# A change to a kernel

A Trainium2 kernel in raw Bass. Each change is traced through the code before it is run; then its result is given, and at the end why.

## The inputs

From the reference program:

~~~python
D_MODEL = 1024
BATCH = 1
SEQ = 256
DEPTH = 2
DEC_BATCH = 8
DEC_SEQ = 8
PAST_LEN = 2048
PAGE_SIZE = 128
MIX_W = D_MODEL
GROUP_W = MIX_W // 4
HEAD_DIM = 64
N_HEADS = GROUP_W // HEAD_DIM
RWKV_DECAY_RANK = 32
RWKV_ICL_RANK = 32
RWKV_GATE_RANK = 64
RWKV_GN_EPS = 64e-5
RWKV_COLS = 3 * GROUP_W + RWKV_DECAY_RANK + RWKV_ICL_RANK + RWKV_GATE_RANK
CONV_K = 4
RG_BLOCKS = N_HEADS
RG_BLOCK_W = GROUP_W // RG_BLOCKS
RG_C = 8.0
RG_COLS = 2 * GROUP_W
GDN_COLS = 4 * GROUP_W + 2 * N_HEADS
GLA_DK = HEAD_DIM // 2
GLA_GATE_RANK = 16
GLA_TAU = 16.0
GLA_COLS = 2 * N_HEADS * GLA_DK + 2 * GROUP_W + GLA_GATE_RANK
IN_COLS = RWKV_COLS + RG_COLS + GDN_COLS + GLA_COLS
D_FF = ((8 * D_MODEL // 3 + 127) // 128) * 128
CHUNK = 64
NORM_EPS = 1e-6
IN_SPLITS = [RWKV_COLS, RWKV_COLS + RG_COLS, RWKV_COLS + RG_COLS + GDN_COLS]
GDN_SPLITS = [3 * GROUP_W, 4 * GROUP_W, 4 * GROUP_W + N_HEADS]
kernel_name = 'hybrid_rwkv7_rglru_gdn_gla_macaron_step'
F32 = jnp.float32
~~~

The reference program's inputs, by name, type and shape:

~~~text
x_prompt: float32 [1, 256, 1024]
x_sample: float32 [8, 8, 1024]
state_rwkv_shift: float32 [2, 8, 896]
state_rwkv_wkv: float32 [2, 8, 4, 64, 64]
state_rglru_conv: float32 [2, 8, 3, 256]
state_rglru_h: float32 [2, 8, 256]
state_gdn_conv: float32 [2, 8, 3, 768]
state_gdn_S: float32 [2, 8, 4, 64, 64]
state_gla_S: float32 [2, 8, 4, 32, 64]
norm_ffn1: float32 [2, 1024]
ffn1_gate: float32 [2, 1024, 2816]
ffn1_up: float32 [2, 1024, 2816]
ffn1_down: float32 [2, 2816, 1024]
norm_mix: float32 [2, 1024]
w_in: float32 [2, 1024, 3224]
w_out: float32 [2, 1024, 1024]
rwkv_mu: float32 [2, 896]
rwkv_w0: float32 [2, 256]
rwkv_w2: float32 [2, 32, 256]
rwkv_a0: float32 [2, 256]
rwkv_a2: float32 [2, 32, 256]
rwkv_g2: float32 [2, 64, 256]
rwkv_k_k: float32 [2, 256]
rwkv_k_a: float32 [2, 256]
rwkv_r_k: float32 [2, 4, 64]
rwkv_ln_w: float32 [2, 256]
rwkv_ln_b: float32 [2, 256]
rg_conv_w: float32 [2, 4, 256]
rg_conv_b: float32 [2, 256]
rg_wa: float32 [2, 4, 64, 64]
rg_ba: float32 [2, 256]
rg_wx: float32 [2, 4, 64, 64]
rg_bx: float32 [2, 256]
rg_lambda: float32 [2, 256]
gdn_conv_w: float32 [2, 4, 768]
gdn_A_log: float32 [2, 4]
gdn_dt_bias: float32 [2, 4]
gdn_norm_w: float32 [2, 64]
gla_g2: float32 [2, 16, 128]
gla_gb: float32 [2, 128]
gla_norm_w: float32 [2, 64]
norm_ffn2: float32 [2, 1024]
ffn2_gate: float32 [2, 1024, 2816]
ffn2_up: float32 [2, 1024, 2816]
ffn2_down: float32 [2, 2816, 1024]
norm_final: float32 [1024]
~~~

## The kernel

This version passes the check below. Parts that the changes do not touch are left out, as marked.

~~~python
from contextlib import ExitStack
import numpy as np
import concourse.bass as bass
from concourse import mybir
F32, F32R, U32 = mybir.dt.float32, mybir.dt.float32r, mybir.dt.uint32
ACT = mybir.ActivationFunctionType
ALU = mybir.AluOpType
D, DEPTH, SEQ, DECB, DECT = 1024, 2, 256, 8, 8
TOK = SEQ + DECB * DECT
GW, HD, NH, DK = 256, 64, 4, 32
CH = 64
NC = TOK // CH
DEC = NC - 1
FF = 2816
KT, FT = D // 128, FF // 128
# ... lines 16 to 20 left out
RING = 4
FFN_UNITS = 3 * FT
IN_TILES = 26
IN0 = FFN_UNITS
# ... lines 25 to 31 stand in the diff
T_RW, T_GDN, T_SMALL, T_Z, T_GLA, T_GT, T_RG, T_RGG = 0, 7, 13, 14, 16, 20, 22, 24
TILE_COL = ([128 * i for i in range(7)] + [GDN0 + 128 * i for i in range(6)] + [None]
            + [GDN0 + 3 * GW + 128 * i for i in range(2)] + [GLA0 + 128 * i for i in range(6)]
            + [RG0 + 128 * i for i in range(4)])
def columns(spec):
    at, out = 0, {}
# ... lines 38 to 41 left out
PAR, PARN = columns([
    ("n1", 8), ("nm", 8), ("n2", 8), ("mu", 7), ("w0", 2), ("a0", 2), ("kk", 2), ("ka", 2), ("rk", 2),
# ... lines 44 to 46 left out
CST, CSTN = columns([
    ("hones", 128), ("ones", 128), ("tri", 256),
    ("lev", 7 * 64), ("cmask", TOK), ("seqm", 8), ("e6", 1), ("e12", 1), ("gne", 1),
    ("one", 1), ("nf", 8)])
SIN, SINN = columns([("shift", 7 * 8), ("rgc", 2 * 8 * 3), ("h", 2 * 8), ("gc", 6 * 8 * 3)])
SOUT, SOUTN = columns([("shift", 7 * 9), ("rgc", 2 * 9 * 3), ("h", 2 * 9), ("gc", 6 * 9 * 3)])
MST, MSTN = columns([("rw", 2 * NSEQ * 64), ("gdn", 2 * NSEQ * 64), ("gla", NSEQ * 64)])
# ... lines 54 to 68 stand in the diff
    "R0_mm": 2, "R0T": 2, "rR_mm": 5, "gR_mm": 5, "rR": 5,
    "gR": 5, "rU_mm": 5, "gU_mm": 5, "rU": 5, "gU": 5, "rM_mm": 4, "gM_mm": 4, "rM": 8, "gM": 8, "out_mm": 3,
    "yo": 3, "yo_dec": 3, "ysq0": 1, "ysq1": 1, "ysq2": 1, "yrs": 2, "mean_mm": 1, "mean_read": 1, "var_mm": 3, "VM": 6, "dec_mm": 3,
    "dec_decay": 3, "dec_add": 3,
}
V_STEPS, A_STEPS, G_STEPS = 114, 34, 17
class Signal:
    def __init__(self, ctx, nc, name, n=1):
# ... lines 77 to 94 stand in the diff
            return ctx.enter_context(nc.sbuf_tensor(name, shape, dt))
        def signal(name, n=1):
            s = Signal(ctx, nc, name, n)
            signals.append(s)
            return s
        signals = []
        x = sb("x", [128, KT, TOK])
        xh = sb("xh", [128, KT, TOK], F32R)
        xl = sb("xl", [128, KT, TOK], F32R)
        raw = sb("raw", [128, RING, 1024])
        wh = sb("wh", [128, RING, 1024], F32R)
        wl = sb("wl", [128, RING, 1024], F32R)
        pr = sb("pr", [128, PARN])
# ... lines 108 to 115 left out
        with nc.sbuf_tensor("hid_h", [128, FT, TOK], F32R) as hid_h, \
                nc.sbuf_tensor("hid_l", [128, FT, TOK], F32R) as hid_l, \
# ... lines 118 to 120 left out
        ps = ctx.enter_context(nc.psum_tensor("ps", [128, 8, 512], F32))
# ... lines 122 to 124 left out
        def P(name, i=0, n=1):
            return pr[:, PAR[name][0] + i:PAR[name][0] + i + n]
        def C(name, i=0, n=None):
            at, w = CST[name]
            return cs[:, at + i:at + i + (w if n is None else n)]
        PT = "q (p t) -> q p t"
        CP = "q (c p t) -> q c p t"
# ... lines 132 to 136 left out
        gz, eG, kbe, qe = (A(u, 640, PT, p=2) for u in (24, 26, 28, 30))
        KQ = A(32, 1280, "q (c p k t) -> q c p k t", c=NC, p=2, k=2)
# ... lines 139 to 145 left out
        xm = A(60, 7 * TOK, PT, p=7)
        sg, cum, Pinv = (A(u, 640, PT, p=2) for u in (67, 69, 71))
        Pprev, kmod, bPi, kPi, bL, kL, kk = (A(u, 640, PT, p=2) for u in (26, 28, 30, 32, 34, 36, 38))
        ra, rsq, rtm = (A(u, 640, PT, p=2) for u in (52, 54, 56))
        gcp = A(73, 6 * CVP, PT, p=6)
        cq = A(52, 6 * TOK, PT, p=6)
        gsq = A(64, 4 * TOK, PT, p=4)
        Gb, Gd, kd, vb = (A(u, 640, PT, p=2) for u in (62, 78, 74, 76))
        E = A(64, 640, CP, c=NC, p=2)
        EM = A(66, 1280, "q (c p k t) -> q c p k t", c=NC, p=2, k=2)
        kq = A(70, 1280, "q (c p k t) -> q c p k t", c=NC, p=2, k=2)
        Gc = tiny[:, 0:10].rearrange("q (c p) -> q c p", c=NC)
# ... lines 158 to 161 left out
        lB, lE, lkd, ltm = (A(u, 320) for u in (78, 61, 66, 67))
        lqs, lks = [A(62, 320), A(63, 320)], [A(64, 320), A(65, 320)]
# ... lines 164 to 176 left out
        nsq = A(49, 8 * TOK, PT, p=8)
# ... lines 178 to 187 left out
        tri = C("tri").rearrange("q (d k t) -> q d k t", d=2, k=2)
        lev = C("lev").rearrange("q (l t) -> q l t", l=7)
        sel = P("glag", 0, 256).rearrange("q (p m) -> q p m", p=2)
        wrg = [P("wa", 0, 128).rearrange("q (p m) -> q p m", p=2), P("wx", 0, 128).rearrange("q (p m) -> q p m", p=2)]
        half = [slice(0, 64), slice(64, 128)]
        I64 = [lev[half[b], 0, :] for b in range(2)]
        def seqs(v, pad, first=0, n=DECT):
            at = (pad + SEQ) if pad else SEQ
            flat = v[..., at:at + DECB * (DECT + pad)]
            if len(v.shape) == 2:
                return flat.rearrange("q (s t) -> q s t", s=DECB)[:, :, first:first + n]
            return flat.rearrange("q p (s t) -> q p s t", s=DECB)[:, :, :, first:first + n]
        def chunked(v):
            return v.rearrange("q p (c t) -> q c p t", c=NC)
        def splits(layer, first, count, split, eng):
            with eng.Fori(0, count // RING) as i:
                for k in range(RING):
# ... lines 205 to 210 stand in the diff
                ps[:, bank:8, :].rearrange("q b t -> q (b t)")
            return flat[:, lo * w:hi * w].rearrange("q (u t) -> q u t", u=hi - lo)
        DEC_BANK = (6, 4, 3)
# ... lines 214 to 220 stand in the diff
        v_step, a_step, g_step = signal("v_step", V_STEPS), signal("a_step", A_STEPS), signal("g_step", G_STEPS)
        sq_ready, xh_ready, xl_ready, x_new = (signal(n, 24) for n in ("sq_ready", "xh_ready", "xl_ready", "x_new"))
        sum_mm, rstd_ready = signal("sum_mm", 3), signal("rstd_ready", 3)
# ... lines 224 to 230 stand in the diff
            eng.wait_ge(s.sem, value).then_inc(passed.sem, 1)
        def plain(eng, s, value):
            eng.wait_ge(s.sem, value)
# ... lines 234 to 282 stand in the diff
                return pe.matmul(out, b, rh, start=False, stop=stop)
            def wsl(s, k):
                return wh[:, s, k * 128:(k + 1) * 128], wl[:, s, k * 128:(k + 1) * 128]
# ... lines 286 to 307 stand in the diff
            def ffn(layer, f):
                base = f * FFN2
# ... lines 310 to 316 stand in the diff
                        gate_up(i, m)
                on(pe, layer, hl_ready, f * FT + FT - 3)
                on(pe, layer, gu_read, f * FT + FT - 1)
                def down(k, i=0, start=False, stop=False):
                    n = base + 2 * FT + k
                    pe.wait_ge(lo_ready.sem, layer * UNITS + i * RING + n + 1)
                    at = bass.ds(i * RING + k, 1)
                    rh = hid_h[:, at, :].rearrange("q a t -> q (a t)")
                    rl = hid_l[:, at, :].rearrange("q a t -> q (a t)")
# ... lines 326 to 332 stand in the diff
                with pe.Fori(0, (FT - 2) // RING) as i:
                    for k in range(1, 1 + RING):
                        down(k, i)
                down(FT - 1, stop=True)
# ... lines 337 to 344 left out
            def lora(layer):
                on(pe, layer, "lora_in")
                lo = P("lora", 0, 256)
                for rows, bank in ((slice(0, 32), 2), (slice(32, 64), 4), (slice(64, 128), 6)):
                    for p in range(2):
                        ins = pe.matmul(ps[:, bank + p, 0:TOK], lo[rows, p * 128:p * 128 + 128], xm[rows, 6, :], start=True, stop=True)
                    put(ins, "lora_mm")
            def rw_sums(layer):
                on(pe, layer, "sg")
                on(pe, layer, "kk_sq")
# ... lines 355 to 383 left out
            def rw_rows(layer):
# ... lines 385 to 415 left out
            def gdn_rows(layer):
# ... lines 417 to 577 left out
            def head_squares(layer, g):
                on(pe, layer, f"ysq{g}")
                on(pe, layer, "yo_dec", g + 1)
                for p in range(2):
                    ins = pe.matmul(ps[:, 2 * g + p, 0:TOK], C("hones"), ysq[g][:, p, :], start=True, stop=True)
                put(ins, "var_mm")
            def dec_states(layer, g):
# ... lines 585 to 590 left out
                for p in range(2):
                    for b in range(2):
# ... lines 593 to 601 left out
                            ins = pe.matmul(o, gkdt[half[b], DEC, p, :], um, start=True, stop=True)
                        else:
# ... lines 604 to 611 stand in the diff
                    on(pe, layer, in_read, m - 1 if m >= RING + 2 else m - 3)
                    tile_mm(layer, IN0 + m, m % 2)
# ... lines 614 to 624 left out
                gdn_rows(layer)
# ... lines 626 to 661 left out
                for m in range(KT):
                    if m in DEC_BANK:
                        on(pe, layer, "dec_add", DEC_BANK.index(m) + 1)
                    tile_mm(layer, OUT0 + m, m)
# ... lines 666 to 683 stand in the diff
                act.wait_ge(sum_mm.sem, layer * 3 + which + 1)
                st(act.activation(lnt[:], ps[:, 7, 0:TOK], ACT.Ln, bias=C("e6"), scale=1.0 / D))
                st.settle()
                act.activation(rstd[:], lnt[:], ACT.Exp, scale=-0.5).then_inc(rstd_ready.sem, 1)
            def ffn(layer, f):
                base = f * FFN2
                def gate(m, i):
                    t = layer * 2 * FT + f * FT + i * 2 + m
                    split_hi(layer, base + RING + 2 * m, i)
                    act.wait_ge(gs_ready.sem, t + 1)
                    act.activation(gus[:, m, :], gus[:, m, :], ACT.Silu).then_inc(sil_ready.sem, 1)
                    split_hi(layer, base + RING + 2 * m + 1, i)
                    act.wait_ge(act_ready.sem, t + 1)
                    at = bass.ds(i * 2 + m, 1)
                    act.activation(hid_h[:, at, :].rearrange("q a t -> q (a t)"), gus[:, m, :], ACT.Copy).then_inc(hh_ready.sem, 1)
# ... lines 699 to 718 stand in the diff
                norm_split(layer, 1, "nm")
                rms(layer, 1)
                for m in range(9):
                    split_hi(layer, IN0 + RING + m)
                on(act, layer, "xm")
                st(act.activation(xm[0:32, 6, :], xm[0:32, 6, :], ACT.Tanh))
                say(act.activation(xm[64:128, 6, :], xm[64:128, 6, :], ACT.Sigmoid), "lora_in")
                for m in range(9, 13):
                    split_hi(layer, IN0 + RING + m)
                on(act, layer, "lora_mm", 1)
                for p in range(2):
                    say(act.activation(sg[:, p, :], ps[:, 2 + p, 0:TOK], ACT.Sigmoid, bias=P("w0", p)), "sg")
                on(act, layer, "lora_mm", 2)
                on(act, layer, "shift_kept")
                for p in range(2):
                    say(act.activation(ra[:, p, :], ps[:, 4 + p, 0:TOK], ACT.Sigmoid, bias=P("a0", p)), "ra")
                on(act, layer, "lora_mm", 3)
                for p in range(2):
                    say(act.activation(rw_g[:, p, :], ps[:, 6 + p, 0:TOK], ACT.Copy), "rw_gc")
                for m in range(13, 17):
                    split_hi(layer, IN0 + RING + m)
# ... lines 740 to 873 left out
                st(act.activation(ysq[0][:], ps[:, 0:2, 0:TOK], ACT.Ln, bias=C("gne"), scale=1.0 / HD))
                on(act, layer, "var_mm", 3)
                st(act.activation(ysq_12[:], ps[:, 2:6, 0:TOK], ACT.Ln, bias=C("e6"), scale=1.0 / HD))
                st.settle()
                say(act.activation(ysq[0][:], ysq[0][:], ACT.Exp, scale=-0.5), "yrs")
                say(act.activation(ysq_12[:], ysq_12[:], ACT.Exp, scale=-0.5), "yrs")
                for g, k0 in ((0, 0), (1, 4), (2, 6)):
                    on(act, layer, "o_ready", g + 2)
                    say(act.activation(xh[:, k0:k0 + 2, :], yo[g][:], ACT.Copy), "o_hi")
                for m in range(26, 26 + KT):
                    split_hi(layer, IN0 + RING + m)
                for name in ("shift_kept", "gc_kept", "rgc_kept", "rg_kept"):
                    on(act, layer, name)
                act.dma_start(sout[bass.ds(layer, 1), :, :].rearrange("a q n -> (a q) n"), so[:]).then_inc(state_out.sem, 16)
                on(act, layer, "dec_add")
                for name in ("rM", "gM", "lS"):
                    on(act, layer, name)
# ... lines 891 to 901 stand in the diff
            act.wait_ge(a_step.sem, DEPTH * A_STEPS + 1)
            act.activation(rstd[:], lnt[:], ACT.Exp, scale=-0.5).then_inc(rstd_ready.sem, 1)
            act.wait_ge(state_out.sem, DEPTH * 32)
        @block.vector
        def _(ve):
# ... lines 907 to 925 stand in the diff
                apart(ve, rstd_ready, rstd_ready.upto(layer, 2 * f + 1))
                def gate(m, i):
                    t = layer * 2 * FT + f * FT + i * 2 + m
                    ve.wait_ge(unit_used.sem, layer * UNITS + i * RING + base + 2 * m + 2)
                    tt(gus[:, m, :], ps[:, 2 * m, 0:TOK], rstd[:], ALU.mult).then_inc(gs_ready.sem, 1)
                    tt(gus[:, 2 + m, :], ps[:, 2 * m + 1, 0:TOK], rstd[:], ALU.mult).then_inc(gu_read.sem, 1)
                    split_lo(layer, base + RING + 2 * m, i)
# ... lines 933 to 935 left out
                    split_lo(layer, base + RING + 2 * m + 1, i)
                    ve.wait_ge(hh_ready.sem, t + 1)
                    at = bass.ds(i * 2 + m, 1)
                    tt(hid_l[:, at, :].rearrange("q a t -> q (a t)"), gus[:, m, :],
                       hid_h[:, at, :].rearrange("q a t -> q (a t)").bitcast(F32), ALU.subtract).then_inc(hl_ready.sem, 1)
# ... lines 941 to 949 stand in the diff
                def evac(m):
                    ve.wait_ge(unit_used.sem, layer * UNITS + IN0 + m + 1)
                    src = ps[:, m if m < RING else m % 2, 0:TOK]
                    padded = {T_RW: (rwp, 1), T_GDN: (gcp, 3), T_RG: (rgp, 3)}
                    for t0, n in ((T_RW, 7), (T_GDN, 6), (T_RG, 2)):
                        if t0 <= m < t0 + n:
                            buf, pad = padded[t0]
                            st(tt(buf[:, m - t0, pad:pad + SEQ], src[:, 0:SEQ], rstd[:, 0:SEQ], ALU.mult))
                            st(tt(seqs(buf[:, m - t0, :], pad, pad), src[:, SEQ:].rearrange("q (s t) -> q s t", s=DECB),
                                  rstd[:, SEQ:].rearrange("q (s t) -> q s t", s=DECB), ALU.mult), in_read)
                            break
                    else:
                        dst = small if m == T_SMALL else gz[:, m - T_Z, :] if T_Z <= m < T_GLA else \
                            gla[:, m - T_GLA, :] if m < T_GT else gt[:, m - T_GT, :] if m < T_RG else rgg[:, m - T_RGG, :]
                        st(tt(dst, src, rstd[:], ALU.mult), in_read)
                    split_lo(layer, IN0 + RING + m)
                def rw_mix():
                    on(ve, layer, "pads")
                    st.settle()
                    st(tt(xm[:, :, 0:SEQ], rwp[:, :, 0:SEQ], rwp[:, :, 1:1 + SEQ], ALU.subtract))
                    st(tt(seqs(xm, 0), seqs(rwp, 1, 0), seqs(rwp, 1, 1), ALU.subtract))
# ... lines 971 to 1015 left out
                def conv(dst, src, tiles, w, name, bias=None, these=None):
# ... lines 1017 to 1053 left out
                def gdn_keys():
# ... lines 1055 to 1065 left out
                    say(ve.tensor_copy(Gc, ps[:, 4, 0:10].rearrange("q (c p) -> q c p", c=NC)), "Gc")
# ... lines 1067 to 1125 left out
                def gla_chain():
# ... lines 1127 to 1129 left out
                    for c in range(DEC):
                        dst = chain_l[:, c + 1, :] if c + 1 < DEC else Mgla[:, 0, :]
# ... lines 1132 to 1147 left out
                def rg_scan():
# ... lines 1149 to 1161 left out
                    first = seqs(rgb, 0, 0, 1).rearrange("q p s t -> q p (s t)")
                    st(tt(first, first, rgt[:, :, 0:DECB], ALU.add))
# ... lines 1164 to 1166 left out
                    for p in range(2):
                        say(ve.tensor_tensor_scan(ri[:, p, :], rga[:, p, :], rgb[:, p, :], 0.0, ALU.mult, ALU.add), "rg_h")
                    st.settle()
                    on(ve, layer, "gates")
                    say(tt(rr[:], ri[:], rgg[:], ALU.mult), "o_ready")
                def o_low(k, src, g):
                    on(ve, layer, "o_hi", g)
                    say(tt(xl[:, k:k + 2, :], src, xh[:, k:k + 2, :].bitcast(F32), ALU.subtract), "o_lo")
# ... lines 1175 to 1177 left out
                        f"XY{g}")
                def inverse(g, l):
# ... lines 1180 to 1185 stand in the diff
                        on(ve, layer, f"inv_mm{g}", 2 * l)
                        say(tt(y_, y_, banks(2 * g, (0, blocks(l))), ALU.subtract), f"XY{g}")
                    if l < 5:
                        turn(g, blocks(l))
                def recurrences():
                    for c in range(NC):
                        on(ve, layer, "gR_mm", c + 1)
                        say(tt(RR[1][:, c], bvt[:, c], ps[:, 1, 0:128].rearrange("q (p t) -> q p t", p=2), ALU.subtract), "gR")
                        on(ve, layer, "gU_mm", c + 1)
# ... lines 1195 to 1198 left out
                        for g, (M, D_) in enumerate(((Mrw, rP), (Mgdn, eG))):
                            on(ve, layer, ("rM_mm", "gM_mm")[g], c + 1)
                            for p in range(2):
                                dst = chain_of[g][:, c + 1, p, :] if c + 1 < DEC else M[:, p, 0, :]
                                say(stt(dst, chain_of[g][:, c, p, :], D_[:, p, t:t + 1], ps[:, 6 + g, p * 64:p * 64 + 64], ALU.mult, ALU.add),
# ... lines 1204 to 1212 left out
                def finish(g):
# ... lines 1214 to 1217 left out
                    if g == 0:
                        for p in range(2):
                            st(ts(y[:, p, :], y[:, p, :], P("lnw", p), P("lnb", p), ALU.mult, ALU.add))
                        st.settle()
                        st(tt(y[:], y[:], rw_bonus[:], ALU.add))
                        st.settle()
                        say(tt(y[:], y[:], rw_g[:], ALU.mult), "o_ready")
                    else:
                        say(stt(y[:], y[:], P("gnw" if g == 1 else "glw"), (gz if g == 1 else gt)[:], ALU.mult, ALU.mult), "o_ready")
                def dec_add(g):
# ... lines 1228 to 1230 left out
                    if g < 2:
                        M = (Mrw, Mgdn)[g]
                        v = M[:, :, 1:, :].rearrange("q p s v -> q p (s v)")
                        say(tt(v, v, ps[:, b0:b0 + 2, :], ALU.add), "dec_add")
# ... lines 1235 to 1244 stand in the diff
                ve.wait_ge(unit_used.sem, layer * UNITS + IN0)
                work = {8: [rw_mix], 12: [rw_decay], 13: [rw_keys], 16: [rw_scaled], 20: [rw_masks],
# ... lines 1247 to 1255 left out
                gdn_keys()
# ... lines 1257 to 1299 left out
                for m in range(IN_TILES, IN_TILES + KT):
                    split_lo(layer, IN0 + RING + m)
# ... lines 1302 to 1315 stand in the diff
                def kept(buf, pad, name, dims):
                    n = pad
# ... lines 1318 to 1321 left out
                apart(gp, state_in, layer * 32 + 32)
                for buf, pad, name, dims in ((rwp, 1, "shift", 7), (gcp, 3, "gc", 6), (rgp, 3, "rgc", 2)):
                    st(gp.memset(buf[:, :, 0:pad], 0.0))
                    src = si[:, SIN[name][0]:SIN[name][0] + SIN[name][1]].rearrange("q (k s t) -> q k s t", k=dims, s=DECB)
                    ins = gp.tensor_copy(seqs(buf, pad, 0, pad), src)
                    say(ins, "pads") if dims == 2 else st(ins)
                say(gp.memset(chain[:], 0.0), "chain_zero")
                on(gp, layer, in_read, 7)
                say(kept(rwp, 1, "shift", 7), "shift_kept")
                on(gp, layer, "kkraw")
                on(gp, layer, "xm")
                say(gp.tensor_tensor(rsq[:], kk[:], kk[:], ALU.mult), "kk_sq")
                on(gp, layer, "rb")
                on(gp, layer, "rw_P")
                say(gp.tensor_tensor(bPi[:], ra[:], Pinv[:], ALU.mult), "bPi")
# ... lines 1337 to 1367 left out
                say(gp.tensor_copy(kq[:, :, :, 1, :], chunked(cq[:, 0:2, :])), "kq_q")
# ... lines 1369 to 1374 left out
                        say(gp.tensor_tensor(EM[:].rearrange("q c p k t -> q (c p) k t")[:, lo:lo + n, j, :], e_, m_, ALU.mult), "EM")
# ... lines 1376 to 1400 left out
                for g in range(3):
# ... lines 1402 to 1411 left out
                    for j, (dst, src) in enumerate(srcs):
                        for p in range(2):
                            ins = gp.tensor_tensor(dst[:, p], src[:, DEC, p, :].unsqueeze(1).broadcast_to([128, DECB, 64]), sm, ALU.mult)
                            say(ins, "VM") if j == len(srcs) - 1 else st(ins)
                    on(gp, layer, "out_mm", g + 1)
                    if g < 2:
                        for p in range(2):
                            v = (Mrw, Mgdn)[g][:, p, 1:, :]
                            d_ = seqs((rP, eG)[g][:, p, :], 0)[:, :, DECT - 1:DECT].broadcast_to([128, DECB, 64])
                            ins = gp.tensor_tensor(v, v, d_, ALU.mult)
                            say(ins, "dec_decay") if p else st(ins)
                    else:
                        v = Mgla[:, 1:, :]
# ... lines 1425 to 1432 stand in the diff
    shapes = {"xT": [128, KT, TOK], "wts": [DEPTH * UNITS, 128, 1024], "par": [DEPTH, 128, PARN], "cst": [128, CSTN],
              "sin": [DEPTH, 128, SINN], "mst": [DEPTH, 128, MSTN]}
    args = [nc.dram_tensor(n, shapes[n], F32, kind="ExternalInput").ap() for n in INS]
    args += [nc.dram_tensor(n, s, F32, kind="ExternalOutput").ap() for n, s in OUTS.items()]
    program(nc, *args)
def constants(norm_final):
    c = np.zeros((128, CSTN), np.float32)
    def put(name, a):
        at, n = CST[name]
# ... lines 1442 to 1445 left out
    put("ones", np.ones((128, 128)))
# ... lines 1447 to 1459 left out
    at, n = CST["nf"]
    c[:, at:at + n] = norm_final.reshape(KT, 128).T
    return c
def tiles(a):
    return np.moveaxis(a.reshape(*a.shape[:-1], -1, 128), -1, -2)
def lay_out(i):
    i = {k: np.asarray(v) for k, v in i.items()}
    L = DEPTH
    x = np.concatenate([i["x_prompt"][0], i["x_sample"].reshape(-1, D)])
    xT = x.T.reshape(KT, 128, TOK).transpose(1, 0, 2)
    def cols(w):
        return w.reshape(KT, 128, -1, 128).transpose(2, 1, 0, 3).reshape(-1, 128, 1024)
    wts = []
# ... lines 1473 to 1478 left out
        for m, at in enumerate(TILE_COL):
# ... lines 1480 to 1482 left out
        for at, src, n in ((0, b0, NH), (32, b0 + NH, NH), (64, GLA_GD, 16)):
            tw[:, T_SMALL * 128 + at:T_SMALL * 128 + at + n] = w[:, src:src + n]
        wts += ffn(1) + [cols(tw), cols(i["w_out"][l])] + ffn(2)
    wts = np.concatenate(wts)
    par = np.zeros((L, 128, PARN), np.float32)
    def put(name, a):
        at, n = PAR[name]
# ... lines 1490 to 1504 left out
        at = PAR["glag"][0] + 64 * h
# ... lines 1506 to 1517 left out
        at, n = MST[name]
# ... lines 1519 to 1522 left out
    return dict(xT=xT, wts=wts, par=par, cst=constants(i["norm_final"]), sin=sin, mst=mst)
def take_back(r):
    y = r["yT"].transpose(1, 0, 2).reshape(D, TOK).T
    L = DEPTH
    so, mo = r["sout"], r["mout"]
    def small_of(name, k, n):
        at, w = SOUT[name]
# ... lines 1530 to 1532 left out
        at, w = MST[name]
# ... lines 1534 to 1548 left out
~~~

## The check

Each version is built for the chip and then run in the instruction-level simulator with its race detector on. The run must end, and the outputs must be finite and agree with the reference within bounds. A version can fail by a data race, a semaphore race, a deadlock, NaN or inf, wrong values, a read of memory that it has not written, or a refusal by the build. The simulator fills memory that was never written with NaN and refuses most reads of bytes that still belong to an earlier tile.

## Change 1, to the kernel above

~~~diff
--- before.py
+++ after.py
@@ -25,7 +25,7 @@
 OUT0 = IN0 + IN_TILES
 FFN2 = OUT0 + KT
 UNITS = FFN2 + FFN_UNITS
-assert FFN2 % RING == 0 and (2 * FT) % RING == 0
+assert (2 * FT) % RING == 0
 RW_COLS, RG_COLS, GDN_COLS = 3 * GW + 128, 2 * GW, 4 * GW + 2 * NH
 RG0, GDN0, GLA0 = RW_COLS, RW_COLS + RG_COLS, RW_COLS + RG_COLS + GDN_COLS
 GLA_GD = GLA0 + 2 * NH * DK + 2 * GW
@@ -54,15 +54,14 @@
 RWP = 1 + SEQ + DECB * (1 + DECT)
 CVP = 3 + SEQ + DECB * (3 + DECT)
 MIX_SIGNALS = {
-    "pads": 1, "chain_zero": 1, "xm": 7, "lora_in": 1, "lora_mm": 3, "sg": 2, "ra": 2,
-    "rw_gc": 2, "shift_kept": 1, "kkraw": 2, "kk_sq": 1, "rkr": 2, "kk_sum": 1, "rk_sum": 1, "cum": 2, "prev": 1,
+    "padded": ("pads", "chain_zero"), "xm": 7, "lora_in": 1, "lora_mm": 3, "sg": 2, "ra": 2,
+    "rw_gc": 2, "shift_kept": 1, "kkraw": 2, "kk_sq": 1, "rkr": 2, "head_sums": ("kk_sum", "rk_sum", "gdn_sum"), "cum": 2, "prev": 1,
     "rw_P": 1, "kk_rn": 1, "rb": 1, "rw_ops": 1, "kPi": 1, "bPi": 1, "bonus": 1, "kbL": 4,
     "rw_pairs": 2, "rw_pairs_read": 6,
-    "rw_rows_mm": 3, "rw_rows": 1, "conv": 6, "cq": 1,
-    "gates": 1, "beta": 1, "gsq": 1, "sp_dt": 1, "gdn_sum": 1, "gdn_rn": 1, "gcum": 1, "Gb_mm": 1, "Gb": 2,
-    "eG": 1, "bb_mm": 1, "Gc_mm": 1, "Gc": 1, "gq": 1, "kq": 1, "kq_q": 1, "vb": 1, "Gdiff": 1, "E": 1, "Glast": 1,
-    "eGd": 1, "kd": 1, "EM": 4, "KQ_mm": 1, "KQ": 3, "gdn_rows_mm": 2, "gdn_rows": 1, "gc_kept": 1,
-    "gla_z": 1, "gla_ab": 1, "gla_q": 1, "gla_min": 1, "gla_ln": 1, "At_zero": 1, "lD": 6, "lE": 6, "lqs": 6,
+    "rw_rows_mm": 3, "rw_rows": 1, "conv": 6, "gdn_act": ("cq", "gsq", "beta", "sp_dt", "gdn_rn"),
+    "gates": 1, "gcum": 1, "gdn_spread": ("Gb_mm", "bb_mm", "Gc_mm"), "Gb": 2, "eG": 1,
+    "gdn_keys": ("gq", "kq", "vb", "Gc", "Gdiff", "Glast", "kd"), "kq_q": 1, "E": 1, "eGd": 1, "EM": 4, "KQ_mm": 1, "KQ": 3, "gdn_rows_mm": 2, "gdn_rows": 1, "gc_kept": 1,
+    "gla_z": 1, "gla_log": ("gla_ab", "gla_ln"), "gla_in": ("gla_q", "gla_min"), "At_zero": 1, "lD": 6, "lE": 6, "lqs": 6,
     "lks": 6, "gla_lev": 7, "gla_take": 14, "lBl": 1, "leB": 1, "lkd": 1, "gla_rows_mm": 2, "gla_rows": 1,
     "xc": 2, "rg_mm": 2, "rg_gates": 4, "sp_lam": 1, "rg_y": 2, "rg_a": 1, "rg_b2": 1, "rg_b": 1, "rg_h": 2,
     "rg_kept": 1, "rgc_kept": 1, "lS_mm": 1, "lS": 4, "o_ready": 4, "o_hi": 4, "o_lo": 4, "LB0": 6, "LB1": 6, "inv_mm0": 10, "inv_mm1": 10, "XY0": 11, "XY1": 11, "T0": 5, "T1": 5,
@@ -77,18 +76,27 @@
         self.sem, self.n, self.given, self.name = ctx.enter_context(nc.semaphore(name)), n, 0, name
     def upto(self, layer, k=None):
         return layer * self.n + (self.n if k is None else k)
+    def one_more(self):
+        self.given += 1
+        return self, self.given
+class Stage:
+    def __init__(self, whole, at):
+        self.sem, self.whole, self.at = whole.sem, whole, at
+    def upto(self, layer, k=None):
+        return self.whole.upto(layer, self.at)
+    def one_more(self):
+        assert self.whole.given % self.whole.n + 1 == self.at, (self.whole.name, self.at)
+        return self.whole.one_more()
 class Steps:
     def __init__(self, eng, own, layer, wait):
         self.eng, self.own, self.layer, self.last, self.wait = eng, own, layer, None, wait
     def __call__(self, ins, sig=None):
         sig = sig or self.own
         ins.then_inc(sig.sem, 1)
-        sig.given += 1
-        self.last = (sig, sig.given)
+        self.last = sig.one_more()
         return ins
     def settle(self):
-        sig, k = self.last
-        self.wait(self.eng, sig, sig.upto(self.layer, k))
+        self.wait(self.eng, *self.last)
 def program(nc, xT, wts, par, cst, sin, mst, yT, sout, mout):
     with ExitStack() as ctx:
         def sb(name, shape, dt=F32):
@@ -205,6 +213,8 @@
                     split(layer, first + k, i)
             for k in range(count // RING * RING, count):
                 split(layer, first + k)
+        def slot(layer, n):
+            return (layer * UNITS + n) % RING
         def banks(bank, runs, w=64):
             lo, hi = runs
             flat = ps[:, bank:bank + 3, :].rearrange("q b t -> q (b t)") if bank <= 5 else \
@@ -214,7 +224,9 @@
         def blocks(level):
             return 10 if level <= 2 else 8
         raw_in = [signal(f"raw_in{s}") for s in range(RING)]
+        x_in = [signal(f"x_in{s}") for s in range(4)]
         const_in, y_out = signal("const_in"), signal("y_out")
+        norms_in = signal("norms_in")
         par_in, state_in, state_out = (signal(n) for n in ("par_in", "state_in", "state_out"))
         hi_ready, lo_ready = signal("hi_ready", UNITS), signal("lo_ready", UNITS)
         unit_used = signal("unit_used", UNITS)
@@ -224,7 +236,13 @@
         gs_ready, gu_read, sil_ready, act_ready, hh_ready, hl_ready = (
             signal(n, 2 * FT) for n in ("gs_ready", "gu_read", "sil_ready", "act_ready", "hh_ready", "hl_ready"))
         in_read = signal("in_read", IN_TILES)
-        S = {name: signal(name, n) for name, n in MIX_SIGNALS.items()}
+        S = {}
+        for name, n in MIX_SIGNALS.items():
+            if isinstance(n, tuple):
+                whole = signal(name, len(n))
+                S.update({part: Stage(whole, k + 1) for k, part in enumerate(n)})
+            else:
+                S[name] = signal(name, n)
         passed = signal("passed")
         OWN_WAITS = (mybir.EngineType.PE, mybir.EngineType.Pool)
         def apart(eng, s, value):
@@ -234,49 +252,53 @@
         def on(eng, layer, s, k=None):
             s = S[s] if isinstance(s, str) else s
             apart(eng, s, s.upto(layer, k)) if eng.engine in OWN_WAITS else eng.wait_ge(s.sem, s.upto(layer, k))
-        def per_slot(s):
-            return len(range(s, UNITS, RING))
         def raw_landed(eng, layer, n, i):
-            s = n % RING
-            eng.wait_ge(raw_in[s].sem, (layer * per_slot(s) + i + n // RING + 1) * 16)
+            eng.wait_ge(raw_in[slot(layer, n)].sem, ((layer * UNITS + n) // RING + i + 1) * 16)
         def slot_free(eng, layer, n, i):
-            if n >= RING:
+            if layer * UNITS + n >= RING:
                 eng.wait_ge(unit_used.sem, layer * UNITS + i * RING + n - RING + 1)
         block = ctx.enter_context(nc.Block())
         @block.sync
         def _(sp):
+            def load(unit, i=0):
+                s = unit % RING
+                sp.dma_start(raw[:, s, :], wts[bass.ds(i * RING + unit, 1), :, :].rearrange("n p c -> (n p) c")) \
+                    .then_inc(raw_in[s].sem, 16)
+            def load_x(s):
+                sp.dma_start(x[:, 2 * s:2 * s + 2, :], xT[:, 2 * s:2 * s + 2, :]).then_inc(x_in[s].sem, 16)
+            def stream(first, end):
+                with sp.Fori(0, (end - first) // RING) as i:
+                    for u in range(first, first + RING):
+                        sp.wait_ge(lo_ready.sem, i * RING + u - RING + 1)
+                        load(u, i)
+                for u in range(first + (end - first) // RING * RING, end):
+                    sp.wait_ge(lo_ready.sem, u - RING + 1)
+                    load(u)
+            load(0)
+            load_x(0)
+            load(1)
+            for s in range(1, 4):
+                load_x(s)
+            load(2)
+            load(3)
             sp.dma_start(cs[:], cst).then_inc(const_in.sem, 16)
-            sp.dma_start(x[:], xT).then_inc(const_in.sem, 16)
-            def load(layer, n, i=0):
-                s = n % RING
-                unit = layer * UNITS + i * RING + n
-                sp.dma_start(raw[:, s, :], wts[bass.ds(unit, 1), :, :].rearrange("n p c -> (n p) c")) \
-                    .then_inc(raw_in[s].sem, 16)
-            with sp.Fori(0, DEPTH) as layer:
-                for n in range(RING):
-                    load(layer, n)
-                held = (OUT0 + RING) // RING - 1
-                assert (OUT0 + RING) % RING == 0
-                for lo, hi in ((0, held), (held, UNITS // RING - 1)):
-                    if lo:
-                        apart(sp, S["rU_mm"], S["rU_mm"].upto(layer))
-                        apart(sp, S["gU_mm"], S["gU_mm"].upto(layer))
-                    with sp.Fori(lo, hi) as i:
-                        for n in range(RING, 2 * RING):
-                            sp.wait_ge(lo_ready.sem, layer * UNITS + i * RING + n - RING + 1)
-                            load(layer, n, i)
-                for n in range(UNITS // RING * RING, UNITS):
-                    sp.wait_ge(lo_ready.sem, layer * UNITS + n - RING + 1)
-                    load(layer, n)
-                apart(sp, lo_ready, layer * UNITS + UNITS)
-            sp.wait_ge(x_new.sem, DEPTH * 24 + KT)
-            sp.dma_start(yT, x[:]).then_inc(y_out.sem, 16)
-            sp.wait_ge(y_out.sem, 16)
+            done = RING
+            for layer in range(DEPTH):
+                held = layer * UNITS + OUT0 + RING
+                stream(done, held)
+                apart(sp, S["rU_mm"], S["rU_mm"].upto(layer))
+                apart(sp, S["gU_mm"], S["gU_mm"].upto(layer))
+                done = held
+            stream(done, DEPTH * UNITS)
+            for s in range(4):
+                sp.wait_ge(x_new.sem, DEPTH * 24 + 2 * s + 2)
+                sp.dma_start(yT[:, 2 * s:2 * s + 2, :], x[:, 2 * s:2 * s + 2, :]).then_inc(y_out.sem, 16)
+            sp.wait_ge(y_out.sem, 64)
         @block.tensor
         def _(pe):
             def put(ins, name):
                 ins.then_inc(S[name].sem, 1)
-                S[name].given += 1
+                S[name].one_more()
             def three(out, a, b, rh, rl, start, stop):
                 pe.matmul(out, a, rh, start=start, stop=False)
                 pe.matmul(out, a, rl, start=False, stop=False)
@@ -286,22 +308,22 @@
             def tile_mm(layer, n, bank, i=0):
                 pe.wait_ge(lo_ready.sem, layer * UNITS + i * RING + n + 1)
                 for k in range(KT):
-                    ins = three(ps[:, bank, 0:TOK], *wsl(n % RING, k), xh[:, k, :], xl[:, k, :], k == 0, k == KT - 1)
+                    ins = three(ps[:, bank, 0:TOK], *wsl(slot(layer, n), k), xh[:, k, :], xl[:, k, :], k == 0, k == KT - 1)
                 ins.then_inc(unit_used.sem, 1)
             def norm_sums(layer, which):
                 for k in range(KT):
                     pe.wait_ge(sq_ready.sem, layer * 24 + which * KT + k + 1)
                     ins = pe.matmul(ps[:, 7, 0:TOK], C("ones"), nsq[:, k, :], start=(k == 0), stop=(k == KT - 1))
                 ins.then_inc(sum_mm.sem, 1)
-            def first_tiles(layer, base, which):
+            def first_tiles(layer, base, which, tiles=range(RING), sums=True):
                 for k in range(KT):
-                    if k == KT - 2:
+                    if k == KT - 2 and sums:
                         norm_sums(layer, which)
                     pe.wait_ge(xl_ready.sem, layer * 24 + which * KT + k + 1)
-                    for m in range(RING):
+                    for m in tiles:
                         if k == 0:
                             pe.wait_ge(lo_ready.sem, layer * UNITS + base + m + 1)
-                        s = (base + m) % RING
+                        s = slot(layer, base + m)
                         ins = three(ps[:, m, 0:TOK], *wsl(s, k), xh[:, k, :], xl[:, k, :], k == 0, k == KT - 1)
                         if k == KT - 1:
                             ins.then_inc(unit_used.sem, 1)
@@ -310,7 +332,12 @@
                 def gate_up(i, m):
                     tile_mm(layer, base + 2 * m, 2 * m, i)
                     tile_mm(layer, base + 2 * m + 1, 2 * m + 1, i)
-                first_tiles(layer, base, 2 * f)
+                if layer == 0 and f == 0:
+                    first_tiles(layer, base, 0, range(0, 2), sums=False)
+                    pe.wait_ge(const_in.sem, 16)
+                    first_tiles(layer, base, 0, range(2, RING))
+                else:
+                    first_tiles(layer, base, 2 * f)
                 with pe.Fori(1, FT // 2) as i:
                     for m in range(2):
                         pe.wait_ge(gu_read.sem, layer * 2 * FT + f * FT + i * 2 + m - 1)
@@ -326,7 +353,7 @@
                     for m in (0, 1, 4, 5, 6, 7, 2, 3):
                         if start and m == 2:
                             on(pe, layer, gu_read, (f + 1) * FT)
-                        ins = three(ps[:, m, 0:TOK], *wsl(n % RING, m), rh, rl, start, stop)
+                        ins = three(ps[:, m, 0:TOK], *wsl(slot(layer, n), m), rh, rl, start, stop)
                     ins.then_inc(unit_used.sem, 1)
                 down(0, start=True)
                 on(pe, layer, hl_ready, (f + 1) * FT)
@@ -604,8 +631,7 @@
                             ins = pe.matmul(ps[r, b0, :], lkt[half[b], DEC, p, :], vm, start=True, stop=True)
                 put(ins, "dec_mm")
             after_tile = {11: [lora], 15: [rw_sums], 19: [rw_products], 22: [rw_rows]}
-            pe.wait_ge(const_in.sem, 32)
-            with pe.Fori(0, DEPTH) as layer:
+            for layer in range(DEPTH):
                 ffn(layer, 0)
                 first_tiles(layer, IN0, 1)
                 for m in range(RING, IN_TILES):
@@ -666,18 +692,29 @@
                 ffn(layer, 1)
             for k in range(KT):
                 pe.wait_ge(sq_ready.sem, DEPTH * 24 + k + 1)
-                ins = pe.matmul(ps[:, 7, 0:TOK], C("ones"), nsq[:, k, :], start=(k == 0), stop=(k == KT - 1))
+                ins = pe.matmul(ps[:, 7, 0:TOK], C("ones"), nsq[:, (k - 1) % KT, :], start=(k == 0), stop=(k == KT - 1))
             ins.then_inc(sum_mm.sem, 1)
         @block.scalar
         def _(act):
             def split_hi(layer, n, i=0):
                 raw_landed(act, layer, n, i)
                 slot_free(act, layer, n, i)
-                act.activation(wh[:, n % RING, :], raw[:, n % RING, :], ACT.Copy).then_inc(hi_ready.sem, 1)
+                s = slot(layer, n)
+                act.activation(wh[:, s, :], raw[:, s, :], ACT.Copy).then_inc(hi_ready.sem, 1)
+            def first_split():
+                for n in range(2):
+                    split_hi(0, n)
+                act.wait_ge(norms_in.sem, 16)
+                for k in range(KT):
+                    act.wait_ge(x_in[k // 2].sem, 16)
+                    act.activation(xh[:, k, :], x[:, k, :], ACT.Copy, scale=P("n1", k)).then_inc(xh_ready.sem, 1)
+                for n in range(2, RING):
+                    split_hi(0, n)
+                for k in range(KT):
+                    act.activation(nsq[:, k, :], x[:, k, :], ACT.Square).then_inc(sq_ready.sem, 1)
             def norm_split(layer, which, name):
                 for k in range(KT):
-                    if which:
-                        act.wait_ge(x_new.sem, layer * 24 + (which - 1) * KT + k + 1)
+                    act.wait_ge(x_new.sem, layer * 24 + (which - 1) * KT + k + 1)
                     act.activation(xh[:, k, :], x[:, k, :], ACT.Copy, scale=P(name, k)).then_inc(xh_ready.sem, 1)
                     act.activation(nsq[:, k, :], x[:, k, :], ACT.Square).then_inc(sq_ready.sem, 1)
             def rms(layer, which):
@@ -699,20 +736,25 @@
                 with act.Fori(0, FT // 2) as i:
                     for m in range(2):
                         gate(m, i)
-                splits(layer, base + 2 * FT + RING, min(FT, UNITS - RING - base - 2 * FT), split_hi, act)
-            with act.Fori(0, DEPTH) as layer:
+                splits(layer, base + 2 * FT + RING, min(FT, (DEPTH - layer) * UNITS - RING - base - 2 * FT), split_hi, act)
+            for layer in range(DEPTH):
                 st = Steps(act, a_step, layer, plain)
                 def say(ins, name):
                     return st(ins, S[name])
-                def fetch(dst, src, sem):
-                    act.dma_start(dst, src[bass.ds(layer, 1), :, :].rearrange("a q n -> (a q) n")).then_inc(sem.sem, 16)
-                fetch(pr[:], par, par_in)
-                for n in range(RING):
-                    split_hi(layer, n)
-                act.wait_ge(const_in.sem, 32)
+                def fetch(dst, src, sem, of=layer):
+                    act.dma_start(dst, src[bass.ds(of, 1), :, :].rearrange("a q n -> (a q) n")).then_inc(sem.sem, 16)
+                if layer == 0:
+                    act.dma_start(pr[:, 0:8], par[0, :, 0:8]).then_inc(norms_in.sem, 16)
+                    act.dma_start(pr[:, 8:], par[0, :, 8:]).then_inc(par_in.sem, 16)
+                    first_split()
+                    act.wait_ge(const_in.sem, 16)
+                else:
+                    act.wait_ge(par_in.sem, layer * 16 + 16)
+                    norm_split(layer, 0, "n1")
+                rms(layer, 0)
                 act.wait_ge(par_in.sem, layer * 16 + 16)
-                norm_split(layer, 0, "n1")
-                rms(layer, 0)
+                if layer:
+                    act.wait_ge(state_out.sem, layer * 32)
                 fetch(si[:], sin, state_in)
                 fetch(ms[:], mst, state_in)
                 ffn(layer, 0)
@@ -891,11 +933,12 @@
                 act.dma_start(mout[bass.ds(layer, 1), :, :].rearrange("a q n -> (a q) n"), ms[:]).then_inc(state_out.sem, 16)
                 norm_split(layer, 2, "n2")
                 rms(layer, 2)
+                on(act, layer, xl_ready)
+                if layer + 1 < DEPTH:
+                    fetch(pr[:], par, par_in, layer + 1)
                 ffn(layer, 1)
-                on(act, layer, x_new)
-                on(act, layer, xl_ready)
-                act.wait_ge(state_out.sem, layer * 32 + 32)
-            for k in range(KT):
+            for n, k in enumerate((KT - 1, *range(KT - 1))):
+                act.wait_ge(x_new.sem, DEPTH * 24 - KT + n + 1)
                 act.activation(nsq[:, k, :], x[:, k, :], ACT.Square).then_inc(sq_ready.sem, 1)
             act.wait_ge(sum_mm.sem, DEPTH * 3 + 1)
             act.activation(lnt[:], ps[:, 7, 0:TOK], ACT.Ln, bias=C("e6"), scale=1.0 / D).then_inc(a_step.sem, 1)
@@ -907,19 +950,19 @@
             tt, ts, stt = ve.tensor_tensor, ve.tensor_scalar, ve.scalar_tensor_tensor
             def split_lo(layer, n, i=0):
                 ve.wait_ge(hi_ready.sem, layer * UNITS + i * RING + n + 1)
-                s = n % RING
+                s = slot(layer, n)
                 tt(wl[:, s, :], raw[:, s, :], wh[:, s, :].bitcast(F32), ALU.subtract).then_inc(lo_ready.sem, 1)
             def norm_low(layer, which, name, scale=None):
                 def add(k):
                     stt(x[:, k, :], ps[:, k, 0:TOK], scale, x[:, k, :], ALU.mult, ALU.add).then_inc(x_new.sem, 1)
                 ahead = RING
-                if which:
+                if scale:
                     for k in range(ahead):
                         add(k)
                 for k in range(KT):
                     ve.wait_ge(xh_ready.sem, layer * 24 + which * KT + k + 1)
                     stt(xl[:, k, :], x[:, k, :], P(name, k), xh[:, k, :].bitcast(F32), ALU.mult, ALU.subtract).then_inc(xl_ready.sem, 1)
-                    if which and k + ahead < KT:
+                    if scale and k + ahead < KT:
                         add(k + ahead)
             def ffn(layer, f):
                 base = f * FFN2
@@ -941,9 +984,9 @@
                 with ve.Fori(0, FT // 2) as i:
                     for m in range(2):
                         gate(m, i)
-                splits(layer, base + 2 * FT + RING, min(FT, UNITS - RING - base - 2 * FT), split_lo, ve)
+                splits(layer, base + 2 * FT + RING, min(FT, (DEPTH - layer) * UNITS - RING - base - 2 * FT), split_lo, ve)
                 ve.wait_ge(unit_used.sem, layer * UNITS + base + FFN_UNITS)
-            with ve.Fori(0, DEPTH) as layer:
+            for layer in range(DEPTH):
                 st = Steps(ve, v_step, layer, plain)
                 def say(ins, name):
                     return st(ins, S[name])
@@ -1180,6 +1223,7 @@
                     y_ = Y[g][:, 0:blocks(l), :]
                     if l == 0:
                         on(ve, layer, f"LB{g}", 1)
+                        ve.wait_ge(lo_ready.sem, layer * UNITS + OUT0 + RING)
                         eye = lev[:, 0, :].unsqueeze(1).broadcast_to([128, 10, CH])
                         say(tt(y_, eye, LB[g][:], ALU.subtract), f"XY{g}")
                     else:
@@ -1235,10 +1279,15 @@
                     else:
                         v = Mgla[:, 1:, :].rearrange("q s v -> q (s v)")
                         say(tt(v, v, ps[:, b0, :], ALU.add), "dec_add")
-                for n in range(RING):
-                    split_lo(layer, n)
-                ve.wait_ge(const_in.sem, 32)
-                norm_low(layer, 0, "n1")
+                if layer == 0:
+                    for n in range(2):
+                        split_lo(layer, n)
+                    norm_low(layer, 0, "n1")
+                    for n in range(2, RING):
+                        split_lo(layer, n)
+                    ve.wait_ge(const_in.sem, 16)
+                else:
+                    norm_low(layer, 0, "n1", 0.5)
                 ffn(layer, 0)
                 norm_low(layer, 1, "nm", 0.5)
                 on(ve, layer, rstd_ready, 2)
@@ -1302,14 +1351,14 @@
                 ve.wait_ge(unit_used.sem, layer * UNITS + FFN2)
                 norm_low(layer, 2, "n2", 1.0)
                 ffn(layer, 1)
-                for k in range(KT):
-                    stt(x[:, k, :], ps[:, k, 0:TOK], 0.5, x[:, k, :], ALU.mult, ALU.add).then_inc(x_new.sem, 1)
+            for k in (KT - 1, *range(KT - 1)):
+                stt(x[:, k, :], ps[:, k, 0:TOK], 0.5, x[:, k, :], ALU.mult, ALU.add).then_inc(x_new.sem, 1)
             ve.wait_ge(rstd_ready.sem, DEPTH * 3 + 1)
             for k in range(KT):
                 stt(x[:, k, :], x[:, k, :], C("nf", k, 1), rstd[:], ALU.mult, ALU.mult).then_inc(x_new.sem, 1)
         @block.gpsimd
         def _(gp):
-            with gp.Fori(0, DEPTH) as layer:
+            for layer in range(DEPTH):
                 st = Steps(gp, g_step, layer, apart)
                 def say(ins, name):
                     return st(ins, S[name])
@@ -1425,8 +1474,8 @@
                         d_ = seqs(lB, 0)[:, :, DECT - 1:DECT].broadcast_to([128, DECB, 64])
                         say(gp.tensor_tensor(v, v, d_, ALU.mult), "dec_decay")
                 apart(gp, state_out, layer * 32 + 32)
-        for s in [v_step, a_step, g_step, in_read] + list(S.values()):
-            assert s.given == s.n, (s.name, s.given)
+        for s in [v_step, a_step, g_step, in_read] + [s.whole if isinstance(s, Stage) else s for s in S.values()]:
+            assert s.given == s.n * DEPTH, (s.name, s.given)
 INS = ("xT", "wts", "par", "cst", "sin", "mst")
 OUTS = {"yT": [128, KT, TOK], "sout": [DEPTH, 128, SOUTN], "mout": [DEPTH, 128, MSTN]}
 def declare(nc):
~~~

### Trace

1. Hunks in order.
- The assert on `FFN2` goes.
- `MIX_SIGNALS` groups some names as tuples. `Stage` maps a name to one count of a shared semaphore, and `Steps` keeps global counts.
- `slot(layer, n)` is added.
- `x_in[0..3]` and `norms_in` are added, and `S` is built with stages.
- `raw_landed` and `slot_free` count globally.
- The sync engine gets `load`, `load_x` and `stream`; the output goes out in four parts.
- PE uses `slot`, splits the first tiles of layer 0, and its layer loop is Python.
- The final sums read `nsq[:, (k - 1) % KT, :]`.
- ACT gets `first_split`, an early `pr` fetch and a moved `state_out` wait.
- VE folds the 0.5 add of layer 0 into `norm_low` of layer 1, adds a `lo_ready` wait in `inverse`, and rotates the last adds.
- GpSimd unrolls, and the assert becomes `s.n * DEPTH`.

2. Constants: FT=22, FFN_UNITS=66, IN0=66, OUT0=92, FFN2=100, UNITS=166. 166 mod 4 is 2, so layer 1 slots shift by two. Does every weight access use the shift? `split_hi`, `split_lo`, `tile_mm`, `first_tiles` and `down` all call `slot(layer, ...)`. The `i*RING` term never changes a slot. `raw_landed` for unit u waits (u//4+1)*16 on slot u%4: unit 166 gives slot 2, 42*16, and slot 2 has received units 2, 6, ..., 166, which is 42 loads. Counts agree.

3. Does `stream` cover all units once? Units 0 to 3 are loaded by hand. `stream(4, 96)` makes 23 trips: the first loads 4..7 after `lo_ready` 1..4, the last loads 92..95. `stream(96, 262)` is 166 units: 41 trips reach 259, and the tail loads 260 and 261. `stream(262, 332)` makes 17 trips to 329, then 330 and 331. Each load waits until `split_lo` of unit u-4 is done, which itself waited for the hi split, so raw reuse is ordered. The hold on `rU_mm` and `gU_mm` stands at 96 and 262, the same place relative to each layer.

4. Splits across the layer edge. `gate` covers base+4 to base+47. Then `splits(base+48, min(22, ...))`: layer 0, f=1 gives min(22, 332-4-100-44=184)=22, units 148..169, so the first four of layer 1 are included. Layer 1, f=1 gives min(22, 18)=18, units 314..331. Total 332. `slot_free` for unit 169 waits `unit_used` 166, the last down of layer 0, which needs only `lo_ready` 166. No cycle.

5. Startup. Sync issues unit 0, x part 0, unit 1, the other x parts, units 2 and 3, then `cs`; nothing waits. ACT: hi 0 and 1, `norms_in`, eight xh with `x_in[k // 2]`, hi 2 and 3, eight squares. VE: lo 0 and 1, eight xl, lo 2 and 3, `const_in`. PE: tiles 0 and 1 on xl 1..8, then `const_in`, then tiles 2 and 3 with sums at k=6. Can PE and VE block each other? VE needs only ACT and the `const_in` DMA here, ACT needs only DMAs, so no. `unit_used` still rises 1, 2, 3, 4. `C("ones")` is read after `const_in`, which now has one DMA of 16.

6. Who orders VE's reads of x and `P("n1")` in layer 0? `ve.wait_ge(xh_ready.sem, ...)`, raised by ACT after `norms_in` and `x_in`. "n1" is first in `PAR`, columns 0 to 8, so the split DMA matches. The rest of pr: ACT waits `par_in` 16 before fetching si and ms, and later reads by others follow ACT's or GpSimd's `state_in` signals. Each in-flight load has its own semaphore, as the DMA page of the Trainium skill advises; `y_out` is shared by four DMAs but only 64 is waited for.

7. x_new counts. Layer 0 gives 8 in which=1 and 8 in which=2, 16 in all. Layer 1 `norm_low(layer, 0, "n1", 0.5)` gives 17..24; ACT's `norm_split(1, 0)` waits 24-8+k+1 = 17+k. Then 25..32 and 33..40. The final adds are 41..48, ACT waits 48-8+n+1, and the output waits 50, 52, 54, 56. All match.

8. PSUM at the seam. VE leaves layer 0 `ffn` after `unit_used` 166, then adds banks 0..3 before xl[0]; PE restarts banks 0..3 only on `xl_ready` 25. Bank 7 is restarted by `norm_sums` after `xl_ready` of k=5, and `add(7)` precedes xl[4] in VE's FIFO. At the end, could the sum hit bank 7 before `add(7)` reads it? The first add is k=7, its count 41 frees ACT's square of 7, and PE's first matmul reads `nsq[:, 7, :]` after `sq_ready` 49. That rotation closes the conflict, and the remaining order 0..6 matches on all three engines.

9. Early pr fetch. ACT waits `on(act, layer, xl_ready)`, count 24 for layer 0, so VE has finished reading "n2" and ACT's own xh reads have completed through `xh_ready`. Mixer reads of pr lie before `norm_low(layer, 2)` and the out tiles. `ffn(layer, 1)` prints no read of P. Layer 1 waits `par_in` 32 before using "n1", and VE reads it after `xh_ready`.

10. State buffers. Layer 1's si and ms loads come after `state_out` 32. GpSimd ends layer 0 with the same wait before layer 1's `kept`; VE's mixer work follows "pads". ACT's last line still waits for 64.

11. Stages. The build-time assert `given % n + 1 == at` is evaluated per engine trace, not in run order, so a group spread over two engines would fail to build. Printed members: `pads` then `chain_zero` are both GpSimd, in order; `Gc` is VE. The `_mm` and `_sum` names look like PE products and the others look grouped by engine. The orders inside `gdn_act`, `gdn_keys`, `gla_log` and `gla_in` lie in omitted lines. Nothing printed contradicts them. `upto` ignores k for stages, which only matters if k is given; no printed call does so.

12. Step counts: `one_more` returns the global count, and `settle` waits on it directly; under the unrolled loop this equals layer*n+k. The final wait `DEPTH * A_STEPS + 1` is unaffected. Semaphores: five are added, seventeen saved.

13. The new `ve.wait_ge(lo_ready.sem, layer * UNITS + OUT0 + RING)` in `inverse`: is 96 reachable before it? `evac(m)` splits unit 70+m, so after m=25 VE has issued unit 95. The call site of `inverse` is omitted. A call from `work` before m=25 would make VE wait on its own later instruction; `gdn_keys()` and `recurrences` material stand after the loop, so a later call is the natural reading.

14. Weighing: no printed line gives a fault. The riskiest new access is the pr overwrite during `ffn(layer, 1)`, closed by `on(act, layer, xl_ready)`. Residual doubts are the omitted stage orders and the omitted `inverse` call. The forecast is a pass.

Verdict before the run: it passes the check (chance of passing: 82 in 100).

### Result

The version passed the check. It also gave the right result on a Trainium2 chip.

## Why change 1 passed

A near version failed with a data race:

~~~text
PsumBankConflict: PSUM bank conflict (core 0): PE WRITE(ps) and the earlier DVE READ(ps) both use PSUM bank 7, partitions 0-31, and nothing orders them: the earlier instruction is DVE instruction #1350 and engine PE is only synchronized with DVE instructions through #1343.
Prior Instruction I-9540 : DVE TensorScalarPtr out=[dt.float32@x_set+2240:[[2560, 128], [1, 320]]] in=[dt.float32@ps_set+3584:[[4096, 128], [1, 320]], 0.5, dt.float32@x_set+2240:[[2560, 128], [1, 320]]] op0=AluOpType.mult reverse0=False op1=AluOpType.add reverse1=False apply_transpose=False is_tensor_scalar_addr=False is_scalar_tensor_tensor=True is_tensor_tensor_scan=False negate_second_output=False  update:S[x_new]++1
[cut]
~~~

From that version to this one:

~~~diff
--- before.py
+++ after.py
@@ -693,5 +693,5 @@
             for k in range(KT):
                 pe.wait_ge(sq_ready.sem, DEPTH * 24 + k + 1)
-                ins = pe.matmul(ps[:, 7, 0:TOK], C("ones"), nsq[:, k, :], start=(k == 0), stop=(k == KT - 1))
+                ins = pe.matmul(ps[:, 7, 0:TOK], C("ones"), nsq[:, (k - 1) % KT, :], start=(k == 0), stop=(k == KT - 1))
             ins.then_inc(sum_mm.sem, 1)
         @block.scalar
@@ -938,6 +938,6 @@
                     fetch(pr[:], par, par_in, layer + 1)
                 ffn(layer, 1)
-            for k in range(KT):
-                act.wait_ge(x_new.sem, DEPTH * 24 - KT + k + 1)
+            for n, k in enumerate((KT - 1, *range(KT - 1))):
+                act.wait_ge(x_new.sem, DEPTH * 24 - KT + n + 1)
                 act.activation(nsq[:, k, :], x[:, k, :], ACT.Square).then_inc(sq_ready.sem, 1)
             act.wait_ge(sum_mm.sem, DEPTH * 3 + 1)
@@ -1352,5 +1352,5 @@
                 norm_low(layer, 2, "n2", 1.0)
                 ffn(layer, 1)
-            for k in range(KT):
+            for k in (KT - 1, *range(KT - 1)):
                 stt(x[:, k, :], ps[:, k, 0:TOK], 0.5, x[:, k, :], ALU.mult, ALU.add).then_inc(x_new.sem, 1)
             ve.wait_ge(rstd_ready.sem, DEPTH * 3 + 1)
~~~

The easiest place to break is the end of the last layer. `add`-style `stt` on DVE still reads `ps[:, k, 0:TOK]` for eight banks while PE restarts bank 7 for the final sum. The old kernel held ACT's squares behind `on(act, layer, x_new)`, all 24 counts of the layer. Change 1 removes that wait and lets each square follow one add.

The near version took k in order 0 to 7. PE's first matmul into `ps[:, 7, 0:TOK]` needed only the square of x 0, so only the first add. Its message fits: PE is synchronized through DVE #1343, and the unordered reader is #1350, seven later, the add of bank 7.

Now `for k in (KT - 1, *range(KT - 1))` puts bank 7's read first. Its `x_new` 41 frees ACT's square of 7, whose `sq_ready` 49 frees the matmul on `nsq[:, (k - 1) % KT, :]` with k = 0. The read is therefore complete before the write.

The deciding rule, in the message and the Trainium skill's PSUM page, is that two engines on one bank and quadrant must be ordered. The page says silicon raises `PSUM_COLLISION`; no run of the near version on a chip is shown. This version also gave the right result on a chip.

The trace in hindsight. The forecast was right. Step 8 decided it: the rotated add order and counts 41 and 49 close the bank 7 conflict. Step 6 is false in "Each in-flight load has its own semaphore": the loads of `si` and `ms` share `state_in`, which is safe because GpSimd waits for the full `layer * 32 + 32`. Step 10 is too wide in "VE's mixer work follows "pads"": the writes of `evac` wait only on `unit_used`, and the first printed wait on "pads" is in `rw_mix`, at tile 8 of `work`. No printed line of `evac` names `si`, `ms` or `so`, so the step's conclusion on the state buffers stands. The other recounted numbers hold, among them 42 loads on slot 2, splits of 22 and 18, and seventeen semaphores saved.

Step 11 rested on omitted orders inside the stage groups, and step 13 on the omitted call of `inverse`. The build's success and the finished run settle both: no stage assert fired, and VE does not wait on its own later split.

To carry over. When a wait on a whole group of reads is relaxed to one per element, check that the first restart of a shared PSUM bank is ordered after the read of that same bank, and not only after the read of another bank that comes first in loop order.
